# A change to a kernel

A Trainium2 kernel in raw Bass. Each change is traced through the code before it is run; then its result is given, and at the end why.

## The inputs

From the reference program:

~~~python
D_MODEL = 1024
BATCH = 1
SEQ = 512
DEPTH = 2
CHUNK = 64
HEAD_DIM = 64
ROPE_THETA = 10000.0
EPS = 1e-6
NEG_INF = -1e30
A_Q_HEADS = 8
A_KV_HEADS = 2
A_WINDOW = 128
A_WIN_CHUNKS = A_WINDOW // CHUNK
B_HEADS = 8
B_PREV_CHUNKS = 8
B_MAX_REL = 128
C_HEADS = 8
C_V_DIM = 2 * HEAD_DIM
Q_BLOCK = 128
A_Q = A_Q_HEADS * HEAD_DIM
A_KV = A_KV_HEADS * HEAD_DIM
A_W = A_Q
B_W = B_HEADS * HEAD_DIM
EVEN_IN = A_Q + 2 * A_KV + A_W + 4 * B_W
EVEN_MIX = A_W + B_W
C_QK = C_HEADS * 2 * HEAD_DIM
C_W = C_HEADS * C_V_DIM
ODD_IN = 2 * C_QK + 2 * C_W
N_EVEN = (DEPTH + 1) // 2
N_ODD = DEPTH // 2
EVEN_SIZES = (A_Q, A_KV, A_KV, A_W, B_W, B_W, B_W, B_W)
N_A_LAYERS = DEPTH // 2
N_B_LAYERS = DEPTH - N_A_LAYERS
DN_ALPHA = (2 * DEPTH) ** 0.25
DN_BETA = (8 * DEPTH) ** -0.25
SSD_EXPAND = 2
SSD_D_INNER = SSD_EXPAND * D_MODEL
SSD_HEAD_DIM = 64
SSD_N_HEADS = SSD_D_INNER // SSD_HEAD_DIM
SSD_N_GROUPS = 8
SSD_HEADS_PER_GROUP = SSD_N_HEADS // SSD_N_GROUPS
SSD_D_STATE = 128
def setup_inputs(seed=0):
    out = dict(first_inputs(seed))
    for name, value in second_inputs(seed + 1).items():
        if name != "x":
            out[name + "_2"] = value
    return out
def setup_inputs(seed=0):
    import zlib
    import numpy as np
    out = dict(_drawn_inputs(seed))
    spreads = {}
    factors = {'ev_norm': 8.0,
     'ev_a_q_norm': 8.0,
     'ev_a_k_norm': 8.0,
     'ev_a_sinks': 8.0,
     'ev_b_q_norm': 8.0,
     'ev_b_k_norm': 8.0,
     'od_norm': 3.398,
     'od_q_norm': 6.374,
     'od_k_norm': 6.62,
     'od_lambda_k1': 3.255,
     'od_lambda_k2': 5.13,
     'od_subln': 7.354,
     'ssd_conv_b_2': 50.256,
     'ssd_D_2': 27.32,
     'ssd_norm_g_2': 25.755,
     'kv_norm_g_2': 8.0,
     'kv_up_k_2': 2.795,
     'q_norm_g_2': 8.0,
     'ffn_conv_b_2': 6.657}
    for name, (base, spread) in spreads.items():
        noise = np.random.default_rng([zlib.crc32(name.encode()), seed]).standard_normal(out[name].shape)
        drawn = base * np.exp(spread * noise) if base else spread * noise
        out[name] = __import__('jax').numpy.asarray(drawn.astype(out[name].dtype))
    for name, factor in factors.items():
        out[name] = (out[name] * factor).astype(out[name].dtype)
    return out
~~~

## The kernel

This version passes the check below. Parts that the changes do not touch are left out, as marked.

~~~python
import math
from contextlib import ExitStack
from dataclasses import dataclass, field
import concourse.bass as bass
from concourse import mybir
import numpy as np
F32 = mybir.dt.float32
F32R = mybir.dt.float32r
I32 = mybir.dt.int32
ACT = mybir.ActivationFunctionType
ALU = mybir.AluOpType
AX = mybir.AxisListType
# ... lines 13 to 16 left out
NSTAGE = 3
NWR = 3
C_ID, C_ONE, C_BLK, C_PERM, C_TRI, C_CAUS = 0, 128, 256, 384, 512, 640
C_INV, C_E6, C_E5, C_SGN, C_E5S, C_L20 = range(768, 774)
C_SEL, C_COS, C_SIN = 774, 808, 1320
# ... lines 22 to 35 left out
for _n, _c in B_SIZES:
    B_OFF[_n] = _o
    _o += _c
B_N = _o
def cols(ap, k, n=128):
    return ap[:, k * n:(k + 1) * n]
# ... lines 42 to 68 stand in the diff
           "y_d": 746, "gnrm": 746, "mask": 112, "bias_s": 285, "bias_m": 112, "neg_sink": 101, "neg_g": 101,
           "sink_mn": 159, "sink_x": 159, "sums": 168, "rec": 177, "rec2": 152, "mix_c": 160, "sub_e": 160,
           "sub_a": 160, "lam_m": 216, "lam_r": 220, "lam_d": 160, "lam_o": 154, "sub_g": 142, "xs": 418, "seg": 343,
           "st0": 189, "st": 285, "dt_b": 292, "dt_o": 292, "dta": 292, "cum_n": 291, "wend_a": 291, "wend_m": 294,
           "rot": 430, "zero": 485, "w_lo": 2396, "cen": 749, "ln_cen": 749, "ln_mul": 749, "res_al": 749, "res_add": 749}
PE_DEEP, DMA_DEEP, HOP, OVERLAP = 165, 2200, 36, 90
# ... lines 75 to 77 left out
        self.ap, self.freed, self.idle = ap, [], True
class Use:
    def __init__(self, slot):
        self.slot, self.ap, self.freed, self.ready = slot, slot.ap, slot.freed, []
        slot.freed, slot.idle = [], False
    def release(self, *ends):
        self.slot.freed, self.slot.idle = list(ends), True
# ... lines 85 to 87 left out
    def release(self, *ends):
        self.ends += ends
        self.left -= 1
        if not self.left:
            self.use.release(*self.ends)
# ... lines 93 to 97 left out
def ring(aps, freed=()):
    out = Ring([Slot(a) for a in aps])
    for s in out.slots:
        s.freed = list(freed)
    return out
@dataclass
class Weight:
# ... lines 105 to 107 left out
    loaded: tuple = None
# ... lines 109 to 119 left out
    def over(self, k, step, i=None):
# ... lines 121 to 129 left out
    step: object = None
    ready: float = 0.0
class Plan:
    def __init__(self, mem, T, weights):
        self.mem, self.T = mem, T
        self.steps = {n: [] for n in STEPS}
        self.place = {k: [] for k in ENGINE}
# ... lines 137 to 142 stand in the diff
        self.slots = slots = [Slot(a) for a in mem["psum"]]
        self.pj, self.aux, self.sb = Ring(slots[0:2]), Ring([slots[2], slots[5]]), Ring(slots[3:5])
        self.at, self.ob = Ring(slots[3:6]), Ring(slots[6:8])
        self.pj3, self.ob3 = Ring(slots[0:3]), Ring(slots[5:8])
        self.tmp, self.long = ring(mem["tmp"]), ring(mem["long"])
        c = mem["const"]
# ... lines 149 to 155 left out
    def when(self, o):
# ... lines 157 to 164 left out
        if isinstance(o, Weight):
            return self.when([o.loaded, o.hi, o.lo])
        return 0.0
    def ready(self, kind, o):
        if kind in ("mm", "mm_half", "mm_tok"):
            x, kk = (o[4], o[5]) if kind == "mm_tok" else (o[3], o[4])
            done = x.half[o[5]] if kind == "mm_half" else x.t
            return max(self.when([done[kk]]), self.when(o[1]), self.when(o[0].bank.freed))
        return self.when(list(o)) + HOP
    def length(self, kind, o):
        n = o[-1] if o and isinstance(o[-1], int) else 0
        if kind == "score":
            return sum(max(n / 2.4, 100) + 14 for _ in o[1])
        if kind == "flip":
            return 109 * n
        if kind == "pv":
# ... lines 181 to 183 left out
        if kind in ("exp", "flip_a", "head_hi", "u_in"):
            return (353 if kind == "exp" else 205) + 0.82 * n
        if kind in ("mn", "flip_d", "add_b", "mix_d", "head_lo", "down_lo"):
            return 160 + 1.04 * n
        whole = LENGTHS.get(kind, LENGTH[ENGINE[kind]])
        return whole if n != 256 else whole / 2 if kind == "ones" else 170 + (whole - 170) / 2
    def put(self, kind, *o):
        name = ENGINE[kind]
        self.steps[name].append((kind, o))
        self.place[kind].append(len(self.steps[name]))
        step = (kind, len(self.place[kind]))
        t = max(self.idle[name], self.ready(kind, o)) + self.length(kind, o)
        self.idle[name] = t - (OVERLAP if name in ("act", "dve") else 0)
        self.ends[step] = t + (PE_DEEP if name == "pe" else DMA_DEEP if kind in DMA else 0)
        return step
# ... lines 199 to 202 left out
    def start(self, rank, gen, last=False):
        task = Task(rank, gen, last)
        at = next((i for i, t in enumerate(self.tasks) if t.rank > rank), len(self.tasks))
        self.tasks.insert(at, task)
        try:
            self.forward(task)
        except StopIteration:
            self.tasks.remove(task)
    def run(self, *gens):
        for rank, gen in gens:
            self.start(rank, gen)
        while any(not (t.last and gens) for t in self.tasks):
# ... lines 215 to 230 left out
            if split is not None and (best is None or split < at):
                self.split_weight(self.nsplit)
# ... lines 233 to 236 left out
            try:
                self.forward(best, self.put(*best.step))
            except StopIteration:
                self.tasks.remove(best)
    def take(self, ring):
        return Use(min((s for s in ring.slots if s.idle), key=lambda s: self.when(s.freed)))
    def taken(self, ring):
        while not ring.free():
            yield ring.free
        return self.take(ring)
    def fence(self):
        return [(k, sum(1 for q, _ in self.steps[n] if q == k)) for n in ("pe", "act", "dve", "pool")
                for k in [q for q, _ in self.steps[n] if q != "table"][-1:]]
    def load(self, m):
        src = self.weights[m]
        n = src.shape[1] if len(src.shape) == 2 else src.shape[1] * src.shape[2]
# ... lines 253 to 262 stand in the diff
        return max(used, loaded, self.idle["act"])
    def split_weight(self, m):
        for d in range(self.nload, min(m + NSTAGE, len(self.weights))):
            self.load(d)
            self.nload = d + 1
        w = self.w[m]
        over = [self.w[m - NWR].used] if m >= NWR else []
        w.hi = self.put("w_hi", w, over)
        w.lo = self.put("w_lo", w)
        self.nsplit = m + 1
        for d in range(self.nload, min(m + 1 + NSTAGE, len(self.weights))):
            self.load(d)
            self.nload = d + 1
# ... lines 276 to 280 left out
    def weight(self, src):
        n = self.ask(src)
        while self.nsplit <= n:
            yield lambda: self.nsplit > n
        return self.w[n]
    def proj_g(self, x, srcs):
        u = Unit((yield from self.taken(self.pj)))
        k0, total = 0, sum(s.shape[1] for s in srcs)
        for src in srcs:
            w = yield from self.weight(src)
            for k in range(src.shape[1]):
# ... lines 292 to 294 left out
                u.done = w.used = yield ("mm", u, w, k, x, kk, kk == 0, kk == total - 1)
# ... lines 296 to 298 left out
    def proj_wide_g(self, x, srcs, banks=None):
# ... lines 300 to 302 left out
        for part in range(len(parts)):
            for i, s in enumerate(srcs):
# ... lines 305 to 307 left out
                for k in range(k0, k0 + s[part].shape[1]):
                    while x.t[k] is None:
                        yield lambda: x.t[k] is not None
                    us[i].done = w.used = yield ("mm", us[i], w, k - k0, x, k, k == 0, False)
# ... lines 312 to 316 left out
        while len(at) < len(srcs) or min(at) < total:
# ... lines 318 to 326 left out
            us[i].done = ws[i].used = yield ("mm", us[i], ws[i], at[i] - k0, x, at[i], at[i] == 0, at[i] == total - 1)
# ... lines 328 to 330 left out
    def proj_border_g(self, x, srcs, done):
        banks = Ring(self.pj.slots + ([] if len(self.pj.slots) > 2 else [self.slots[7]]))
        ns, us, at, total = [self.ask(s) for s in srcs], [], [], srcs[0].shape[1]
        def more():
            return len(us) < len(ns) and self.nsplit > ns[len(us)] and banks.free()
# ... lines 336 to 338 left out
        while len(us) < len(ns) or any(a != [total, total] for a in at):
# ... lines 340 to 348 left out
            us[j].done = w.used = yield ("mm_half", us[j], w, k, x, k, i, k == 0, k == total - 1)
# ... lines 350 to 353 left out
    def proj_halves_g(self, x, srcs, done):
        ws = []
        for i in range(2):
            for j, parts in enumerate(srcs):
                u = Unit((yield from self.taken(self.pj)))
                kk, total = 0, sum(s.shape[1] for s in parts)
                for n, s in enumerate(parts):
# ... lines 361 to 363 left out
                    for k in range(s.shape[1]):
                        u.done = w.used = yield ("mm_half", u, w, k, x, kk, i, kk == 0, kk == total - 1)
# ... lines 366 to 368 left out
    def proj_tok_g(self, x, srcs, us):
        k0, total = 0, sum(s.shape[1] for s in srcs)
        for src in srcs:
            w = yield from self.weight(src)
            n = src.shape[2]
            for k in range(src.shape[1]):
# ... lines 375 to 377 left out
                for b in range(4):
                    us[b].done = w.used = yield ("mm_tok", us[b], w, k, n, x, kk, b, kk == 0, kk == total - 1)
            w.over = True
            k0 += src.shape[1]
    def split_g(self, src, hi, lo, ready, freed, n=512):
        a = yield ("split_hi", src, hi, ready, freed, n)
        return (yield ("split_lo", src, hi, lo, a, n))
# ... lines 385 to 387 left out
    def rms_g(self, bank, summed, srcs, toks, gain, x, freed, i=None):
# ... lines 389 to 396 left out
        for k in range(len(srcs) + 2):
            if k < len(srcs):
                v = yield from self.taken(self.tmp)
                v.ready = [(yield ("nrm", v.ap[:, cs], v.freed, srcs[k], gain(k), root, t, toks[k], n))]
# ... lines 401 to 408 left out
    def halves_g(self, src, ready, dst, parts, freed=()):
# ... lines 410 to 414 left out
        dst.ready = ends
# ... lines 416 to 431 left out
        dst.ready = his + twice + ends
# ... lines 433 to 436 left out
    def qk_prep_g(self, u, gain, rope, key, pool, done):
        s = yield from self.taken(self.tmp)
        a = yield ("qsq", s, u)
        st = yield from self.taken(self.aux)
        r = yield from self.taken(self.tmp)
        t = yield ("blk", st, s, a)
# ... lines 443 to 446 left out
        b = yield ("qk_n", g, u, gain, r, tr)
        u.bank.release(b)
        r.release(b)
        g.ready = [b]
        if rope:
            g = yield from self.rope_g(g)
        dst = yield from self.taken(pool)
        g.release(*(yield from (self.split_q_g if key == "q" else self.split_k_g)(g.ap, g.ready, dst)))
        done(dst)
# ... lines 456 to 469 stand in the diff
    def flip_g(self, blocks, n, ready, pts):
        pt = yield from self.taken(pts)
        tb = yield from self.taken(self.aux)
        t = yield ("flip", tb, blocks, ready, n)
        on = "flip_a" if self.idle["act"] < self.idle["dve"] else "flip_d"
        pt.ready = [(yield (on, pt, tb, t, 128 * n))]
        tb.release(pt.ready[0])
        return pt, t
class LayerNorm:
    def __init__(self, P, gain, bias, x=None):
        self.P, self.res, self.gain, self.bias, self.x = P, P.mem["res"], gain, bias, x
        self.kept = [[] for _ in range(8)]
        self.tok, self.c, self.after, self.squares, self.acc, self.freed = {}, {}, {}, [], None, None
    def center(self, k):
        P, x = self.P, self.res[:, k, :]
# ... lines 485 to 487 left out
        s.ready = [(yield ("csq", s.ap, s.freed, x, self.c[k], 512))]
        self.after[k] = list(s.ready)
# ... lines 490 to 508 left out
    def add(self, k, tok):
        P, res = self.P, self.res
# ... lines 511 to 518 left out
        if k == 3:
            self.pivot = yield from P.taken(Ring(P.slots[3:4]))
            self.p_used = []
            t = yield ("ones", self.pivot.ap, self.pivot.freed, self.first.ap, self.first.ready, True, True, 512)
# ... lines 523 to 530 left out
        P = self.P
# ... lines 532 to 540 left out
    def half(self, i, toks):
        P, res, cs = self.P, self.res, HALF[i]
        part = lambda b: b.ap[:, cs]
        acc, shift, pivot, d = part(self.acc), part(self.shift), part(self.pivot), part(self.d)
        acc_t, shift_t, c, after = list(self.acc_t), list(self.shift_t), dict(self.c), {}
# ... lines 546 to 561 left out
        tm = yield ("ones", part(mean), mean.freed, shift, shift_t, True, True, 256)
        self.shift.release(tm)
        ts = yield ("ones", part(sq), sq.freed, acc, acc_t, True, True, 256)
# ... lines 565 to 591 left out
    def store(self, i, j):
        if j % 2:
            self.P.put("out", i, j - 1, [kept[-1] for kept in self.kept[j - 1:j + 1]])
class SquareNorm:
    def __init__(self, P, gain, x):
        self.P, self.res, self.gain, self.x, self.acc, self.freed = P, P.mem["res"], gain, x, None, None
        self.toks = [None] * 8
    def add(self, k, tok):
        P = self.P
        self.toks[k] = tok
        s = yield from P.taken(P.tmp)
        s.ready = [(yield ("sq", s.ap, s.freed, self.res[:, k, :], tok, 512))]
# ... lines 604 to 613 left out
    def half(self, i, toks):
        P, cs = self.P, HALF[i]
# ... lines 616 to 626 left out
        t = yield ("ones", part(bank), bank.freed, acc, acc_t, True, True, 256)
# ... lines 628 to 631 left out
        self.P, self.res, self.x, self.freed = P, P.mem["res"], x, freed
# ... lines 633 to 645 left out
def outputs(P, y, srcs, evac, norm, third=lambda: [], wide=3, halves=1, begin=None):
# ... lines 647 to 669 left out
        norm.freed = P.fence()
# ... lines 671 to 676 left out
    yield from P.proj_halves_g(y, [srcs(j) for j in range(k0, 8)], lambda i, j, u: P.start(2, post_half(i, j, u)))
# ... lines 678 to 685 left out
class Gates:
    def __init__(self, P, sg, over):
        self.P, self.sg, self.over = P, sg, over
        self.raw, self.t, self.early = {}, [None] * 8, 0
        self.beside = {5: [4], 6: [5], 7: [6, 7]}
    def first(self, j, u):
        if not self.early:
            self.P.put("table", "silu_and_others", [])
# ... lines 694 to 696 left out
        if None not in self.t[0:4]:
            self.P.put("table", "natural_log_exp_and_others", [])
    def bring(self, j, u):
        self.raw[j] = yield ("gate_in", self.sg[:, j, :], u, self.over)
        u.bank.release(self.raw[j])
        if j % 2:
            P = self.P
            P.put("table", "silu_and_others", [])
            for i in (j - 1, j):
                self.t[i] = P.put("gate_s", self.sg[:, i, :], self.raw[i])
            P.put("table", "natural_log_exp_and_others", [])
class Halves:
    def __init__(self, P, n):
        self.P, self.n, self.small = P, n, n <= 256
    def banks(self):
        P, n = self.P, self.n
# ... lines 713 to 730 left out
    def freed(self, uses):
        return [u.freed for u in uses]
def even_layer(P, norm):
# ... lines 734 to 737 left out
    for _, _, l0, l1 in mem["kz"]:
        P.zeroed = [P.put("zero", z) for z in (l0[64:128, :], l1[0:64, :])]
    P.put("table", "natural_log_exp_and_others", [])
    x = Acts(H, L, 8)
    gates = Gates(P, mem["e_sg"], [])
    def first_norm(i):
# ... lines 744 to 755 left out
        bank = yield from P.taken(P.aux)
        t = yield ("ones", bank.ap[:, cs], bank.freed, acc.ap[:, cs], [t, P.pload], True, True, 256)
# ... lines 758 to 763 left out
    qs, ks = ring(mem["qz"]), ring(mem["kz"])
    rl, pr, pts = ring(mem["small"]), ring(mem["pr"]), ring(mem["e_pt"])
    got = {}
    negsink = lambda fb: mem["bro"][:, B_OFF["sink"] + fb:B_OFF["sink"] + fb + 5:4]
    def bias():
        for n in ("a_qn", "b_qn"):
            tgain.append((yield ("neg_g", P.V(n), P.pload)))
        for h in range(8):
            t = yield ("bias_s", bt[:, h, :], P.B("t256", h), P.bload)
            tb.append((yield ("bias_m", bt[0:64, h, 192:256], t)))
            if h == 0:
                tneg.append((yield ("neg_sink", P.B("sink", 0, 8), P.later)))
# ... lines 776 to 781 left out
    def va_post(u):
# ... lines 783 to 785 left out
        bank = yield from P.taken(P.aux)
        t = yield ("va_t", bank, vf, t)
        vf.release(t)
        tv.append((yield ("va_out", va, bank, t)))
        bank.release(tv[-1])
    def vb_post(b, u):
        t = yield ("v_in", vb[:, b, :], u, [])
        u.bank.release(t)
        tv.append(t)
    def stream():
        yield from P.proj_border_g(x, [w[j] for j in range(3)], lambda j, u: P.start(4, gates.first(j, u)))
# ... lines 797 to 807 left out
        for fb in range(1, 8):
# ... lines 809 to 813 left out
            for j in gates.beside.get(fb, ()):
                u = yield from P.proj_g(x, [w[j]])
                P.start(5, gates.bring(j, u))
        rt.extend((yield from outputs(P, y, lambda j: [T["e_out"][j]], evac, norm, third, halves=2)))
    def finish(fb, ob, mn, sm, ends):
# ... lines 819 to 830 left out
        f = yield ("feat", ob, o, t)
# ... lines 832 to 839 left out
    def back(fb, i, kb0, halves, tiles, ob, mn, sm, ends):
        nb = halves.n // 128
        for hs in ([(0, 1)] if halves.small else [(0,), (1,)]):
# ... lines 843 to 848 left out
            for at, hh in enumerate(hs):
                vs = [va[:, kb0 + b, hh * 64:hh * 64 + 64] if fb < 4 else
                      vb[:, kb0 + b, (2 * fb - 8 + hh) * 64:(2 * fb - 7 + hh) * 64] for b in range(nb)]
                t = yield ("pv", ob, (2 * i + hh) * 64, 64, [pt.ready, tv],
# ... lines 853 to 857 left out
    def attend():
        while len(tv) < 5 or len(tb) < 8:
            yield lambda: len(tv) == 5 and len(tb) == 8
        for fb in range(8):
# ... lines 862 to 868 left out
            for i in range(4):
# ... lines 870 to 874 left out
                for hh in range(2):
                    t.append((yield ("score", g.s[:, hh, :], [(q.ap[hh], k.ap[hh]), (q.ap[hh], k.ap[2 + hh])], i, kb0,
# ... lines 877 to 912 left out
def odd_layer(P, x, rt, parts, freed, over):
# ... lines 914 to 922 left out
    for j in range(2):
        lq, lk = (mem["lqk"][:, 128 * j + o:128 * j + o + 64] for o in (0, 64))
        t = P.put("lam_m", lq, lk, P.lload)
        t = P.put("lam_r", lam[:, j:j + 1], lq, t)
        tl.append(P.put("lam_e", lam[:, j:j + 1], t))
    t = P.put("lam_d", lam, tl)
    tlam = P.put("lam_o", lam, t)
    tsub = P.put("sub_g", P.V("subln"), P.pload)
    tgain = P.put("neg_g", P.V("od_qn"), P.pload)
    qs, ks, rl, rs, pr, pts = (ring(mem[n], over) for n in ("qz", "kz", "small", "r8", "o_pr", "o_pt"))
# ... lines 933 to 940 left out
    def v_post(b, half, u):
        t = yield ("v_in", v[:, b, half * 512:(half + 1) * 512], u, over)
        u.bank.release(t)
        tv.append(t)
    def stream():
        yield from P.proj_border_g(x, [w[j] for j in range(3)], lambda j, u: P.start(4, gates.first(j, u)))
# ... lines 947 to 956 left out
        for h in range(1, 8):
            yield from prep(h, 8 + h, "od_qn", "q", qs)
            u = yield from prep(h, 16 + h, "od_kn", "k", ks)
            for j in gates.beside.get(h, ()):
                u = yield from P.proj_g(x, [w[j]])
                P.start(5, gates.bring(j, u))
        freed.append(u.done)
        yield from outputs(P, y, lambda j: [T["o_out"][j]], evac, parts, third)
    def finish(h, ob, mn, sm, rr, to):
# ... lines 966 to 980 left out
        f = yield ("feat", ob, o, [t2, ends])
# ... lines 982 to 989 left out
    def back(h, i, g, ready, ob, mn, sm, rr, to):
# ... lines 991 to 993 left out
        t = yield ("pv", ob, i * 128, 128, [pt.ready, tv], [cols(pt.ap, b) for b in range(nb)],
# ... lines 995 to 999 left out
    def attend():
        while len(tv) < 8:
            yield lambda: len(tv) == 8
        for h in range(8):
# ... lines 1004 to 1009 left out
            for i in range(4):
# ... lines 1011 to 1014 left out
                for a in range(2):
                    t.append((yield ("score", g.s[:, a, :], [(q.ap[a], k.ap[a]), (q.ap[a], k.ap[2 + a])], i, 0,
# ... lines 1017 to 1051 left out
def ssd(P, x, norm, over):
# ... lines 1053 to 1055 left out
    pj2, P.pj = P.pj, P.pj3
    tmps = P.tmp
    spare = tmps.slots[2:]
    P.tmp = Ring(tmps.slots[0:2])
# ... lines 1060 to 1062 left out
    def steps(u):
# ... lines 1064 to 1067 left out
        t = yield ("dt_t", bank, s1, t)
# ... lines 1069 to 1079 left out
    def decay():
        cb = yield from P.taken(P.at)
        t = yield ("cumsum", cb, dta, dec["dta"])
# ... lines 1083 to 1094 left out
    xr, zr = ring(mem["s_xbc"], old), ring(mem["s_z"], old)
    one = {n: ring([mem[n]], old) for n in ("s_bt", "s_xdt", "s_xw", "s_st", "s_u")}
    one["s_cbm"] = ring([blocks(spare[0].ap, 128)], old)
    seg, ec = ring([s.ap for s in spare[1:4]], old), ring([s.ap for s in spare[4:7]], old)
# ... lines 1099 to 1110 left out
    def zsilu(G):
        G.gate_t += [P.put("zsilu", G.z.ap[:, j, :], G.z_t[j]) for j in range(2)]
    def last_gates():
        while 7 not in got or None in got[7].z_t:
            yield lambda: 7 in got and None not in got[7].z_t
        P.put("table", "silu_and_others", [])
        zsilu(got[7])
        P.put("table", "natural_log_exp_and_others", [])
    def scan(g):
# ... lines 1120 to 1124 left out
        P.put("table", "silu_and_others", [])
        x_t = [P.put("xsilu", X[:, j, :], G.x_t[j]) for j in (2, 3, 0, 1)]
        if g:
            zsilu(got[g - 1])
        P.put("table", "natural_log_exp_and_others", [])
# ... lines 1130 to 1134 left out
        t = yield ("bc_t", tb, X, x_t)
# ... lines 1136 to 1220 left out
    def group_norm(g, y2):
# ... lines 1222 to 1229 left out
        t = yield ("ones", bank.ap, bank.freed, ss[0].ap, [t], True, True, 512)
# ... lines 1231 to 1280 left out
    P.pj = pj2
def ffn(P, layer, x, kept, norm, over):
# ... lines 1283 to 1286 left out
    pj2, P.pj = P.pj, Ring([P.slots[i] for i in (0, 1, 7, 3)])
    at, halves, gated = y.t, {}, []
    wc = lambda tap, c: P.V("fw", (layer * 3 + tap) * 44 + c)
    def post(c, u):
# ... lines 1291 to 1296 left out
        if c == j:
            if not gated:
                P.put("table", "silu_and_others", [])
            t = yield ("fsilu", a, t)
            gated.append(t)
            if len(gated) == 22:
                P.put("table", "natural_log_exp_and_others", [])
        a.ready = [t]
# ... lines 1305 to 1322 left out
        yield from outputs(P, y, down, evac, norm, wide=1)
    evac = lambda j, u, cs: ("res_al", res[:, j, cs], u, cs, [kept[j], x.t[j]])
    P.run((8, stream()))
    P.pj = pj2
def rotation(P):
    ti, tp, tf = (yield from P.taken(P.tmp)), (yield from P.taken(P.tmp)), (yield from P.taken(P.tmp))
    pi32, ang, kf = ti.ap.bitcast(I32), tp.ap, tf.ap
    ld = P.put("pos_in", pi32, ti.freed)
# ... lines 1331 to 1336 left out
    for off, quarter in ((C_SIN, 0.0), (C_COS, 0.25)):
        dst = P.c(off, 512)
        t = yield ("rot", "turns", kf, ang, quarter, [tang, tf.freed, P.rope_used] + tabs)
# ... lines 1340 to 1350 left out
    t1 = yield ("sine", P.c(C_SIN, 512), tabs)
    t2 = yield ("sine", P.c(C_COS, 512), tabs)
    t1 = yield ("rot", "times", P.c(C_SIN, 512), P.c(C_SIN, 512), P.c(C_SGN, 1), [t1])
    P.rope_ready = [t1, t2]
def mla(P, x, kept, norm, over):
# ... lines 1356 to 1363 left out
        dst.ready = [(yield ("lat", dst, u, over))]
        u.bank.release(*dst.ready)
    def latent(us, gain, c, freed):
        bank = yield from P.taken(P.aux)
        for k, u in enumerate(us):
# ... lines 1369 to 1372 left out
            t = yield ("ones", bank.ap, bank.freed, s.ap, q, k == 0, k == len(us) - 1, 512)
            s.release(t)
        yield from P.rms_g(bank, t, [u.ap for u in us], [u.ready for u in us], lambda k: P.V(gain, k), c, freed)
    v = mem["m_v"]
    tv = []
    def v_post(b, half, u):
        t = yield ("v_in" if b % 2 else "v_a", v[:, b, half * 512:(half + 1) * 512], u, over)
# ... lines 1380 to 1388 left out
    kr.freed = [over]
# ... lines 1390 to 1392 left out
    def k_turn():
        while not g.ready:
            yield lambda: g.ready
        turned = yield from P.rope_g(g)
        turned.release(*(yield from P.split_one_g(turned.ap, turned.ready, kr)))
# ... lines 1398 to 1408 left out
        q.ready = [t]
        u.bank.release(t)
        got["q"][h] = q
    def r_post(h, u):
        c = yield from P.taken(P.tmp)
        c.ready = [(yield ("q_in", c, u, -scale))]
        u.bank.release(c.ready[0])
        turned = yield from P.rope_g(c)
        r = yield from P.taken(rings["m_qr"])
        r0, r1 = r.ap
        turned.release(*(yield from P.halves_g(turned.ap, turned.ready, r, [(up, r0[up, :], r0[down, :]),
                                                                           (down, r1[down, :], r1[up, :])])))
        got["r"][h // 2] = r
    def stream():
# ... lines 1423 to 1430 left out
        for n in ("m_qn", "m_kn", "m_qr", "small", "m_p", "m_pt"):
            rings[n] = ring(mem[n], [over, u.done])
# ... lines 1433 to 1449 left out
    def finish(h, ob, mn, sm, to):
# ... lines 1451 to 1455 left out
        f = yield ("feat", ob, o, t)
# ... lines 1457 to 1459 left out
    def back(h, i, p, n, e, ob, mn, sm, to):
# ... lines 1461 to 1463 left out
        t = yield ("pv", ob, i * 128, 128, [pt.ready, tv], [cols(pt.ap, b) for b in range(nb)],
# ... lines 1465 to 1469 left out
    def attend():
        for h in range(8):
# ... lines 1472 to 1479 left out
            for i in range(4):
# ... lines 1481 to 1483 left out
                t = yield ("score", S, [(qh, kh), (ql, kh), (qh, kl), (qrot, krh), (qrot, krl)], i, 0, s.freed,
# ... lines 1485 to 1505 left out
def order(mem, T, weights):
    P = Plan(mem, T, weights)
    P.pload = [P.put("const_in"), P.put("vec_in")]
    P.xload = ([], [])
    for i in range(2):
        for k in range(2):
            t = P.put(f"x_in{2 * i + k}", i, k)
            P.xload[i].extend([t] * 4)
        if i == 0:
            for m in range(min(NSTAGE, len(weights))):
                P.load(m)
                P.nload = m + 1
    P.later = [P.put("bro_in"), P.put("table_in")]
    P.rope_ready = P.later
    P.lload = [P.put("lqk_in")]
    P.bload = [P.put("bias_in"), P.later]
# ... lines 1522 to 1525 left out
    x2, freed = acts(), []
# ... lines 1527 to 1540 left out
class Lane:
    def __init__(self, e, P, S):
        self.e, self.P, self.S, self.seen = e, P, S, {}
    def wait_ge(self, step):
        if isinstance(step, list):
            for s in step:
                self.wait_ge(s)
        elif step is not None:
# ... lines 1549 to 1555 stand in the diff
def pe_program(e, P, S):
    pe = Lane(e, P, S)
    ident, ones = P.c(C_ID), P.c(C_ONE)
    for kind, o in P.steps["pe"]:
        if kind == "mm":
            u, w, k, x, kk, first, last = o
# ... lines 1562 to 1569 left out
            e.matmul(u.bank.ap, lo, x.h[:, kk, :], start=False, stop=last).then_inc(S["mm"], 1)
        elif kind == "mm_half":
# ... lines 1572 to 1581 left out
            e.matmul(out, lo, x.h[:, kk, part], start=False, stop=last,
                     skip_group_check=True).then_inc(S["mm_half"], 1)
        elif kind == "mm_tok":
# ... lines 1585 to 1594 left out
            e.matmul(out, x.l[:, kk, toks], hi, start=False, stop=last).then_inc(S["mm_tok"], 1)
        elif kind == "ones":
            out, freed, x, ready, first, last, n = o
            if first:
                pe.wait_ge(freed)
            pe.wait_ge(ready)
            e.matmul(out, ones, x, start=first, stop=last, skip_group_check=True).then_inc(S["ones"], 1)
        elif kind == "blk":
            st, s, squared = o
# ... lines 1604 to 1614 stand in the diff
            pe.wait_ge(ready)
            for j, (q, k) in enumerate(passes):
                t = e.matmul(out, q[:, i * 128:i * 128 + 128], k[:, kb0 * 128:kb0 * 128 + n], start=(j == 0),
                             stop=(j == len(passes) - 1))
            t.then_inc(S["score"], 1)
        elif kind == "flip":
# ... lines 1621 to 1625 left out
            t.then_inc(S["flip"], 1)
        elif kind == "pv":
# ... lines 1628 to 1633 left out
            t.then_inc(S["pv"], 1)
        elif kind == "feat":
# ... lines 1636 to 1639 left out
            t.then_inc(S["feat"], 1)
        elif kind == "va_t":
# ... lines 1642 to 1646 left out
            t.then_inc(S["va_t"], 1)
        elif kind == "dt_t":
# ... lines 1649 to 1654 left out
            t.then_inc(S["dt_t"], 1)
        elif kind == "cumsum":
# ... lines 1657 to 1661 left out
            e.matmul(cb.ap[:, 128:256], ones, flat, start=True, stop=True).then_inc(S["cumsum"], 1)
        elif kind == "bc_t":
# ... lines 1664 to 1668 left out
            t.then_inc(S["bc_t"], 1)
# ... lines 1670 to 1722 left out
def act_program(e, P, S):
# ... lines 1724 to 1726 left out
    for kind, o in P.steps["act"]:
        if kind == "table":
# ... lines 1729 to 1731 left out
        elif kind == "w_hi":
            w, over = o
            act.wait_ge(w.loaded)
            act.wait_ge(over)
            e.activation(P.mem["wh"][w.m % NWR][:, 0:w.n], P.mem["stage"][w.m % NSTAGE][:, 0:w.n],
# ... lines 1737 to 1868 left out
        elif kind == "a_exp":
            alog, loaded = o
            act.wait_ge(loaded)
# ... lines 1872 to 1943 left out
def dve_program(e, P, S):
    dve = Lane(e, P, S)
    for kind, o in P.steps["dve"]:
        if kind == "nrm":
# ... lines 1948 to 1951 left out
            e.scalar_tensor_tensor(x, src, gain, r, ALU.mult, ALU.mult).then_inc(S["nrm"], 1)
        elif kind == "split_lo":
            src, hi, lo, rounded, n = o
            dve.wait_ge(rounded)
            e.tensor_tensor(lo, src, hi.bitcast(F32), ALU.subtract).then_inc(S["split_lo"], 1)
        elif kind == "v_in":
# ... lines 1958 to 1960 left out
            e.tensor_copy(dst, u.bank.ap).then_inc(S["v_in"], 1)
        elif kind == "va_out":
            va, bank, ready = o
            dve.wait_ge(ready)
            e.tensor_copy(va, blocks(bank.ap, 128)).then_inc(S["va_out"], 1)
        elif kind == "bias_s":
            bt, far, loaded = o
            dve.wait_ge(loaded)
            e.tensor_scalar(bt, bt, far, -1.0, ALU.subtract, ALU.mult).then_inc(S["bias_s"], 1)
        elif kind == "bias_m":
            bt, scaled = o
            dve.wait_ge(scaled)
            e.memset(bt, FAR).then_inc(S["bias_m"], 1)
        elif kind == "neg_sink":
            sink, loaded = o
            dve.wait_ge(loaded)
            e.tensor_scalar(sink, sink, -1.0, None, ALU.mult).then_inc(S["neg_sink"], 1)
        elif kind == "neg_g":
            gain, loaded = o
            dve.wait_ge(loaded)
            e.tensor_scalar(gain, gain, -0.125, None, ALU.mult).then_inc(S["neg_g"], 1)
        elif kind == "qk_n":
            dst, u, (gain, gain_ready), r, rooted = o
            dve.wait_ge(gain_ready)
            dve.wait_ge(rooted)
# ... lines 1986 to 1997 stand in the diff
            dve.wait_ge(cos_part)
            e.tensor_tensor(dst.ap, dst.ap, x.ap, ALU.add).then_inc(S["rope_add"], 1)
        elif kind == "mask":
            s, scored = o
            dve.wait_ge(scored)
# ... lines 2003 to 2037 left out
        elif kind == "o_n":
# ... lines 2039 to 2041 left out
            e.tensor_tensor(blocks(out.ap, n), blocks(ob.ap, n),
                            r.unsqueeze(2).to_broadcast([128, 512 // n, n]), ALU.mult).then_inc(S["o_n"], 1)
        elif kind == "y_g":
            y, ob, gain, gate, turned, ready = o
            dve.wait_ge(turned)
            dve.wait_ge(ready)
            dve.freed(y)
            if gain is None:
                e.tensor_tensor(y.ap, ob.ap, gate, ALU.mult).then_inc(S["y_g"], 1)
            else:
                e.scalar_tensor_tensor(y.ap, ob.ap, gain, gate, ALU.mult, ALU.mult).then_inc(S["y_g"], 1)
# ... lines 2053 to 2062 left out
        elif kind == "lam_m":
            lq, lk, loaded = o
            dve.wait_ge(loaded)
            e.tensor_tensor(lq, lq, lk, ALU.mult).then_inc(S["lam_m"], 1)
# ... lines 2067 to 2078 left out
        elif kind == "sub_g":
            gain, loaded = o
            dve.wait_ge(loaded)
            e.tensor_scalar(gain, gain, 1.0 - LAMBDA_INIT, None, ALU.mult).then_inc(S["sub_g"], 1)
        elif kind == "sub_e":
            out, total, eps, ready = o
            dve.wait_ge(ready)
            e.scalar_tensor_tensor(out, total, eps, total, ALU.mult, ALU.mult).then_inc(S["sub_e"], 1)
# ... lines 2087 to 2094 left out
        elif kind == "mix_c":
            c, total, lam, inverted = o
            dve.wait_ge(inverted)
            e.scalar_tensor_tensor(c, total, c, lam[:, 3:4], ALU.mult, ALU.mult).then_inc(S["mix_c"], 1)
        elif kind == "mix_d":
            p, p2, c, ready, n = o
            dve.wait_ge(ready)
            e.scalar_tensor_tensor(p, p2, c, p, ALU.mult, ALU.add).then_inc(S["mix_d"], 1)
        elif kind == "tap":
            v, u, weight, sh, ready = o
            dve.wait_ge(ready)
            e.scalar_tensor_tensor(v[:, sh:], u.bank.ap[:, 0:SEQ - sh], weight, v[:, sh:], ALU.mult,
                                   ALU.add).then_inc(S["tap"], 1)
        elif kind == "xs":
            dst, at, tb, hh, scale, turned, scale_ready = o
            dve.wait_ge(turned)
# ... lines 2111 to 2113 left out
            e.tensor_tensor(dst.ap[:, :, at * 64:(at + 1) * 64], src[:, :, hh, :],
                            scale.unsqueeze(2).to_broadcast([128, 4, 64]), ALU.mult).then_inc(S["xs"], 1)
        elif kind == "cbm":
# ... lines 2117 to 2119 left out
            e.tensor_tensor(cbm.ap, blocks(bank.ap, 128), P.c(C_TRI).unsqueeze(1).to_broadcast([128, 4, 128]),
                            ALU.mult).then_inc(S["cbm"], 1)
# ... lines 2122 to 2127 left out
        elif kind == "seg_m":
# ... lines 2129 to 2131 left out
            e.tensor_tensor(sg.ap, sg.ap, cbm.ap.rearrange("p a b -> p (a b)"), ALU.mult).then_inc(S["seg_m"], 1)
# ... lines 2133 to 2137 left out
        elif kind == "st":
# ... lines 2139 to 2142 left out
            e.scalar_tensor_tensor(st.ap[:, at(c)], st.ap[:, at(c - 1)], cc.ap[:, c * 128 + 127:c * 128 + 128],
                                   us.ap[:, at(c)], ALU.mult, ALU.add).then_inc(S["st"], 1)
        elif kind == "cc_m":
# ... lines 2146 to 2149 left out
            e.tensor_tensor(cc.ap, cc.ap, X[:, 3, :], ALU.mult).then_inc(S["cc_m"], 1)
        elif kind == "y_d":
# ... lines 2152 to 2155 left out
            e.scalar_tensor_tensor(yg.ap, x, skip, yb.ap, ALU.mult, ALU.add).then_inc(S["y_d"], 1)
        elif kind == "y_z":
# ... lines 2158 to 2160 left out
            e.tensor_tensor(yg.ap, yg.ap, z, ALU.mult).then_inc(S["y_z"], 1)
# ... lines 2162 to 2166 left out
        elif kind == "gnrm":
# ... lines 2168 to 2170 left out
            e.scalar_tensor_tensor(yg, yg, gain, r, ALU.mult, ALU.mult).then_inc(S["gnrm"], 1)
# ... lines 2172 to 2185 left out
        elif kind == "dta":
# ... lines 2187 to 2189 left out
            e.scalar_tensor_tensor(dta, dt, -1.0, P.B("alog", 0, 32).unsqueeze(1).to_broadcast([128, 4, 32]),
                                   ALU.mult, ALU.mult).then_inc(S["dta"], 1)
        elif kind == "cum_n":
            cum, cb, summed = o
            dve.wait_ge(summed)
            e.tensor_scalar(cum.rearrange("p a b -> p (a b)"), cb.ap[:, 0:128], -1.0, None,
                            ALU.mult).then_inc(S["cum_n"], 1)
# ... lines 2197 to 2205 left out
        elif kind == "wend_m":
# ... lines 2207 to 2209 left out
            e.tensor_tensor(flat(wend), flat(wend), flat(dt), ALU.mult).then_inc(S["wend_m"], 1)
# ... lines 2211 to 2214 left out
        elif kind == "res_al":
# ... lines 2216 to 2218 left out
            e.scalar_tensor_tensor(res, res, ALPHA, u.bank.ap[:, part], ALU.mult, ALU.add).then_inc(S["res_al"], 1)
        elif kind == "var":
# ... lines 2221 to 2223 left out
            e.scalar_tensor_tensor(d, sq, 1.0 / 1024, d, ALU.mult, ALU.subtract).then_inc(S["var"], 1)
        elif kind == "ln_cen":
# ... lines 2226 to 2229 left out
            e.scalar_tensor_tensor(x, mean, -1.0 / 1024, x, ALU.mult, ALU.add).then_inc(S["ln_cen"], 1)
        elif kind == "ln_mul":
# ... lines 2232 to 2234 left out
            e.tensor_tensor(x, x, r, ALU.mult).then_inc(S["ln_mul"], 1)
# ... lines 2236 to 2239 left out
        elif kind == "cen":
# ... lines 2241 to 2244 left out
            e.scalar_tensor_tensor(x, pivot, -1.0 / 512, x, ALU.mult, ALU.add).then_inc(S["cen"], 1)
# ... lines 2246 to 2257 left out
        elif kind == "ftap":
            a, u, weight, sh, ready = o
            dve.wait_ge(ready)
            e.scalar_tensor_tensor(a.ap[:, sh:], u.bank.ap[:, 0:SEQ - sh], weight, a.ap[:, sh:], ALU.mult,
                                   ALU.add).then_inc(S["ftap"], 1)
        elif kind == "fmul":
# ... lines 2264 to 2266 left out
            e.tensor_tensor(a, a, b, ALU.mult).then_inc(S["fmul"], 1)
# ... lines 2268 to 2274 left out
        elif kind == "down_lo":
            src, hi, lo, rounded, scale, n = o
            dve.wait_ge(rounded)
            e.scalar_tensor_tensor(lo, src, scale, hi.bitcast(F32), ALU.mult, ALU.subtract).then_inc(S["down_lo"], 1)
        elif kind == "rot":
# ... lines 2280 to 2283 left out
            elif what == "times":
                e.tensor_scalar(out, args[0], args[1], None, ALU.mult).then_inc(S["rot"], 1)
            elif what == "turns":
                e.tensor_scalar(out, args[0], 1.0 / (2 * math.pi), args[1], ALU.mult, ALU.add).then_inc(S["rot"], 1)
            elif what == "less":
                e.scalar_tensor_tensor(out, args[0], args[1], args[2], ALU.mult, ALU.add).then_inc(S["rot"], 1)
# ... lines 2290 to 2293 left out
def pool_program(e, P, S):
    pool = Lane(e, P, S)
    for kind, o in P.steps["pool"]:
        if kind == "w_lo":
            w, = o
            pool.wait_ge(w.hi)
            e.tensor_tensor(P.mem["wl"][w.m % NWR][:, 0:w.n], P.mem["stage"][w.m % NSTAGE][:, 0:w.n],
                            P.mem["wh"][w.m % NWR][:, 0:w.n].bitcast(F32), ALU.subtract).then_inc(S["w_lo"], 1)
        elif kind == "rope_c":
            dst, g, ready, table = o
            pool.wait_ge(ready)
# ... lines 2305 to 2310 stand in the diff
    for kind, o in P.steps["sp"]:
        if kind[:4] == "w_in":
            w, over = o
            dst = mem["stage"][w.m % NSTAGE][:, 0:w.n]
            if len(w.src.shape) == 3:
                dst = dst.rearrange("p (a b) -> p a b", a=w.src.shape[1])
            sp.wait_ge(over)
# ... lines 2318 to 2321 left out
            e.dma_start(mem["res"][:, part[0], part[1]], T["x"][:, part[0], part[1]]).then_inc(S[kind], 16)
        elif kind == "bro_in":
            e.dma_start(mem["bro"], T["bro"]).then_inc(S["bro_in"], 16)
        elif kind == "table_in":
            e.dma_start(mem["const"][:, C_COS:C_N], T["const"][:, C_COS:C_N]).then_inc(S["table_in"], 16)
        elif kind == "bias_in":
# ... lines 2328 to 2333 stand in the diff
            e.dma_start(dst, T["pos"]).then_inc(S["pos_in"], 16)
        elif kind == "out":
            i, k, kept = o
            sp.wait_ge(kept)
            e.dma_start(P.out[:, k:k + 2, HALF[i]], mem["res"][:, k:k + 2, HALF[i]]).then_inc(S["out"], 16)
    sp.wait_ge(("out", 8))
def build(nc, T, out):
    with ExitStack() as ctx:
        sem = lambda n: ctx.enter_context(nc.semaphore(n))
        S = {kind: sem("s_" + kind) for kind in ENGINE if kind != "table"}
# ... lines 2344 to 2364 left out
        mem["stage"] = [at(f"st{i}", o + i * 4 * K, [128, 1024]) for i in range(NSTAGE)]
        o += NSTAGE * 4 * K
        mem["const"] = at("const", o, [128, C_N])
        mem["s_ct"] = at("s_ct", o + 4 * C_SIN, [128, 512], F32R)
# ... lines 2369 to 2429 left out
        P = order(mem, T, order(mem, T, []).seen)
        P.out = out
# ... lines 2432 to 2447 left out
def constants():
# ... lines 2449 to 2453 left out
    c[:, C_PERM:C_PERM + 128] = (p[:, None] == (p ^ 32)[None, :])
# ... lines 2455 to 2460 left out
    c[:, C_SIN:C_SIN + 512] = np.sin(ang) * sign[:, None]
# ... lines 2462 to 2540 left out
~~~

## The check

Each version is built for the chip and then run in the instruction-level simulator with its race detector on. The run must end, and the outputs must be finite and agree with the reference within bounds. A version can fail by a data race, a semaphore race, a deadlock, NaN or inf, wrong values, a read of memory that it has not written, or a refusal by the build. The simulator fills memory that was never written with NaN and refuses most reads of bytes that still belong to an earlier tile.

## Change 1, to the kernel above

~~~diff
--- before.py
+++ after.py
@@ -42,27 +42,27 @@
 def blocks(ap, n):
     return ap.rearrange("p (a b) -> p a b", b=n)
 STEPS = {
-    "pe": ("mm", "mm_half", "mm_tok", "ones", "blk", "perm", "score", "flip", "pv", "feat", "va_t", "dt_t", "cumsum",
+    "pe": ("mm", "mm_half", "mm_tok", "ones", "blk", "score", "flip", "pv", "feat", "va_t", "dt_t", "cumsum",
            "bc_t", "x_t", "cb", "u_mm", "cum_t", "cum_b", "y_mm"),
     "act": ("w_hi", "table", "sq", "ln", "rs", "split_hi", "gate", "va_in", "qsq", "exp", "sink", "flip_a",
             "sub_sq", "lam_e", "conv0", "z_in", "xsilu", "zsilu", "bt", "u_in", "cc_e", "sg_e", "dt_in", "dt_abs",
             "dt_e", "dt_ln", "a_exp", "ct_hi", "sel", "wend_e", "gsq", "gln", "grs", "msq", "ln_out", "ln_hi", "csq",
             "f0", "fsilu", "sine", "lat", "q_in", "v_a", "head_hi", "gate_in", "gate_s"),
-    "dve": ("nrm", "split_lo", "v_in", "va_out", "bias_s", "bias_m", "neg_sink", "neg_g", "qk_n", "rope_s", "rope_add",
+    "dve": ("nrm", "split_lo", "v_in", "va_out", "bias_s", "bias_m", "neg_sink", "neg_g", "qk_n", "rope_add",
             "mask", "add_b", "mn", "sink_mn", "flip_d", "sink_x", "sums", "rec", "o_n", "y_g", "res_add", "acc",
             "lam_m", "lam_r", "lam_d", "lam_o", "sub_g", "sub_e", "sub_a", "rec2", "mix_c", "mix_d", "tap", "xs",
             "cbm", "seg", "seg_m", "st0", "st", "cc_m", "y_d", "y_z", "gadd", "gnrm", "dt_b", "dt_o", "dta", "cum_n", "ct_lo",
             "wend_a", "wend_m", "x8", "res_al", "var", "ln_cen", "ln_mul", "ln_lo", "cen", "shift", "first", "ftap",
             "fmul", "rot", "zero", "head_lo", "down_lo"),
-    "pool": ("w_lo", "rope_c"),
+    "pool": ("w_lo", "rope_c", "rope_s"),
     "sp": ("w_in0", "w_in1", "w_in2", "x_in0", "x_in1", "x_in2", "x_in3", "bro_in", "table_in", "bias_in", "lqk_in",
-           "pos_in", "out"),
+           "pos_in", "out", "turn0", "turn1"),
     "actq": ("const_in", "vec_in"),
 }
 ENGINE = {kind: name for name, kinds in STEPS.items() for kind in kinds}
 DMA = set(STEPS["sp"]) | set(STEPS["actq"])
 LENGTH = {"pe": 440, "act": 620, "dve": 692, "pool": 1280, "sp": 1300, "actq": 1300}
-LENGTHS = {"mm": 681, "mm_half": 362, "mm_tok": 681, "ones": 857, "blk": 857, "perm": 857, "cumsum": 960, "bc_t": 330, "dt_t": 270,
+LENGTHS = {"mm": 681, "mm_half": 362, "mm_tok": 681, "ones": 857, "blk": 857, "turn0": 2000, "turn1": 2000, "cumsum": 960, "bc_t": 330, "dt_t": 270,
            "cb": 896, "cum_b": 240, "cum_t": 900, "sel": 210, "y_mm": 1750, "w_hi": 1048, "table": 1283, "conv0": 778, "f0": 778, "ln": 680,
            "exp": 0, "lam_e": 204, "sub_sq": 570, "sink": 283, "ln_out": 803, "dt_abs": 309, "dt_e": 309,
            "dt_ln": 309, "a_exp": 213, "wend_e": 311, "bt": 480, "nrm": 747, "qk_n": 750, "tap": 749, "ftap": 749,
@@ -137,6 +137,7 @@
         self.weights, self.seen = weights, []
         self.w = []
         self.nsplit = self.nload = 0
+        self.turns = ring(["turn0", "turn1"])
         self.idle = {n: 0.0 for n in STEPS} | {"sp": 1200.0, "actq": 700.0}
         self.ends = {}
         self.tasks = []
@@ -253,10 +254,14 @@
         w = Weight(m, src, n)
         self.w.append(w)
         over = [self.w[m - NSTAGE].hi, self.w[m - NSTAGE].lo] if m >= NSTAGE else self.xload[0] if m else []
-        w.loaded = self.put(f"w_in{m % NSTAGE}", w, over)
+        def bring():
+            w.loaded = yield (f"w_in{m % NSTAGE}", w, over)
+        self.start(0, bring(), True)
     def next_split(self):
         m = self.nsplit
         if m >= len(self.weights) or (m >= NWR and not self.w[m - NWR].over):
+            return None
+        if m < self.nload and self.w[m].loaded is None:
             return None
         used = self.when(self.w[m - NWR].used) if m >= NWR else 0.0
         loaded = self.when(self.w[m].loaded) if m < len(self.w) else 0.0
@@ -456,14 +461,14 @@
     def rope_g(self, g):
         x = yield from self.taken(self.tmp)
         dst = yield from self.taken(self.tmp)
-        rp = yield from self.taken(self.aux)
-        t = yield ("perm", rp, g, g.ready)
+        way = yield from self.taken(self.turns)
+        t = yield (way.ap, x, g, g.ready, [x.freed, way.freed])
         b2 = yield ("rope_c", dst, g, g.ready, self.rope_ready)
-        b1 = yield ("rope_s", x, rp, t, self.rope_ready)
-        rp.release(b1)
+        b1 = yield ("rope_s", x, t, self.rope_ready)
+        way.release(b1)
         b3 = yield ("rope_add", dst, x, b1, b2)
         x.release(b3)
-        g.release(t, b2)
+        g.release(b2, b1)
         dst.ready = [b3]
         self.rope_used = [b1, b2]
         return dst
@@ -1549,7 +1554,7 @@
             kind, n = step
             of, place = (kind, n) if kind in DMA else (ENGINE[kind], self.P.place[kind][n - 1])
             if place > self.seen.get(of, 0):
-                self.e.wait_ge(self.S[kind], 16 * n if kind in DMA else n)
+                self.e.wait_ge(self.S[kind], (64 if kind[:4] == "turn" else 16) * n if kind in DMA else n)
                 self.seen[of] = place
     def freed(self, use):
         self.wait_ge(use.freed)
@@ -1604,11 +1609,6 @@
             pe.freed(st)
             pe.wait_ge(squared)
             e.matmul(st.ap, P.c(C_BLK), s.ap, start=True, stop=True).then_inc(S["blk"], 1)
-        elif kind == "perm":
-            rp, g, ready = o
-            pe.freed(rp)
-            pe.wait_ge(ready)
-            e.matmul(rp.ap, P.c(C_PERM), g.ap, start=True, stop=True).then_inc(S["perm"], 1)
         elif kind == "score":
             out, passes, i, kb0, freed, ready, n = o
             pe.wait_ge(freed)
@@ -1986,12 +1986,6 @@
             dve.wait_ge(u.done)
             dve.freed(dst)
             e.scalar_tensor_tensor(dst.ap, u.bank.ap, gain, r.ap, ALU.mult, ALU.mult).then_inc(S["qk_n"], 1)
-        elif kind == "rope_s":
-            x, rp, permuted, table = o
-            dve.wait_ge(permuted)
-            dve.wait_ge(table)
-            dve.freed(x)
-            e.tensor_tensor(x.ap, rp.ap, P.c(C_SIN, 512), ALU.mult).then_inc(S["rope_s"], 1)
         elif kind == "rope_add":
             dst, x, sin_part, cos_part = o
             dve.wait_ge(sin_part)
@@ -2305,6 +2299,11 @@
             pool.wait_ge(table)
             pool.freed(dst)
             e.tensor_tensor(dst.ap, g.ap, P.c(C_COS, 512), ALU.mult).then_inc(S["rope_c"], 1)
+        elif kind == "rope_s":
+            x, turned, table = o
+            pool.wait_ge(turned)
+            pool.wait_ge(table)
+            e.tensor_tensor(x.ap, x.ap, P.c(C_SIN, 512), ALU.mult).then_inc(S["rope_s"], 1)
 def sp_program(e, P, S):
     sp = Lane(e, P, S)
     mem, T = P.mem, P.T
@@ -2328,6 +2327,12 @@
             e.dma_start(mem["e_bias"], T["bias"]).then_inc(S["bias_in"], 16)
         elif kind == "lqk_in":
             e.dma_start(mem["lqk"], T["lqk"]).then_inc(S["lqk_in"], 16)
+        elif kind[:4] == "turn":
+            x, g, ready, freed = o
+            sp.wait_ge(ready)
+            sp.wait_ge(freed)
+            for r in range(0, 128, 32):
+                e.dma_start(x.ap[r ^ 32:(r ^ 32) + 32, :], g.ap[r:r + 32, :]).then_inc(S[kind], 16)
         elif kind == "pos_in":
             dst, freed = o
             sp.wait_ge(freed)
~~~

### Trace

1. The hunks in order.
 - The `STEPS` tuples drop `perm`, move `rope_s` from dve to pool, and add `turn0`/`turn1` to sp. Semaphores are built from `ENGINE`, so the net growth is one.
 - `LENGTHS` loses `perm` and gains the two turns. This feeds the planner only.
 - `Plan.__init__` gains `self.turns`, a two-slot ring of the strings `turn0` and `turn1`.
 - `load` now makes the `w_in` step through a rank 0 task. `next_split` returns None while a load already asked for has `loaded` None.
 - `rope_g` takes a turn slot instead of an aux PSUM bank, moves g to x by DMA, and multiplies x in place on pool.
 - `Lane.wait_ge` uses 64 per turn step.
 - The PE `perm` and DVE `rope_s` branches go. A pool `rope_s` branch and an sp `turn` branch appear.

2. Kind names. `way.ap` is the slot's string, so the yielded tuple starts with `turn0` or `turn1`. `put` finds `ENGINE["turn0"]` as sp and `DMA` contains it, since `DMA` is built from `STEPS["sp"]`. The operands are `(x, g, ready, freed)`, and the sp branch unpacks four. Pool unpacks `x, turned, table`, and the yield gives `x, t, self.rope_ready`. `kind[:4] == "turn"` catches only those two names. The arity and the names agree.

3. Does the DMA make the same permutation as the matmul? The constant is `p[:, None] == (p ^ 32)[None, :]`, so output row m is g row m^32. The loop has r = 0, 32, 64, 96 and writes rows 32, 0, 96, 64, each 32 rows from `g.ap[r:r + 32, :]`. Row 5 of g lands in row 37 of x, and row 100 lands in row 68. This matches. The four destinations cover 128 partitions once each, with no overlap. Partition steps sit in dim 0 only. Both sides are SBUF: pool's `rope_c` already reads g, and the Trainium skill says pool cannot read PSUM. The declarations of the tmp tensors are left out; x and g serve as ordinary float operands.

4. Semaphore arithmetic. Each of the four DMAs increments by 16, so one turn step adds 64. The first use of turn0 is awaited at 64, the second at 128, the tenth at 640. In `(64 if kind[:4] == "turn" else 16) * n if kind in DMA else n` the multiplication binds inside the outer conditional, so `w_in` keeps 16*n and compute kinds keep n.

 The Trainium skill's DMA page warns that DMAs sharing a semaphore make intermediate counts meaningless. Here the four share one, but the wait is for the full sum of all issued, so every part has landed.

5. Can use n+1 of turn0 add counts before the waiter of use n has passed? The slot is released with `way.release(b1)`, b1 being `rope_s`, which waits for the turn. The next user passes `way.freed` in its list, and sp does `sp.wait_ge(freed)` before `dma_start`. Use n+1 is thus issued only after `rope_s` n has completed, which is after its wait on 64n. Three ropes in flight would need a third slot, and `taken(self.turns)` makes the third hold back. This closes the semaphore question.

6. The x buffer. The removed DVE branch had `dve.freed(x)`, so who waits now? `x.freed` is in the turn's freed list and sp waits for it before writing. Pool then waits `turned`, multiplies x in place, and DVE's `rope_add` waits b1 before reading. x is released with b3. The chain is whole.

7. The g buffer. The old release was `(t, b2)`; the new one is `(b2, b1)`. The DMA reading g is ordered before b1 by `pool.wait_ge(turned)`, and b2 covers the read by `rope_c`. sp waits `g.ready` before reading. A next writer of g follows b1 and so the DMA.

8. Wait elision in `rope_add`. b1 and b2 are now both pool steps. After waiting b1, `seen["pool"]` holds b1's place, so the wait on b2 is skipped. Is b2 earlier? The generator yields `rope_c` before `rope_s`, so its place is lower. The GPSIMD page says each Q7 core starts instruction N+1 only after its share of N, and completion needs all eight cores. Completion of b1 therefore implies b2. The page's warning concerns a pool instruction reading another core's partitions. `rope_s` reads x, written by DMA and awaited, and its lanes stay in place. Closed.

9. Sin table. Pool reads `P.c(C_SIN, 512)` after `rope_ready`. Later `rotation` rewrites it and waits `rope_used`. If two ropes interleave, `rope_used` may name one whose b1 is not the last. The rewrite by `rot` runs on DVE, after the other rope's `rope_add`, and that instruction waited its own b1. `s_ct` lies over the same bytes; its freeing list is in left-out lines. `fence` includes the last pool step, so `rope_s` is covered wherever a fence is used.

10. The loads as tasks. The danger is `w_hi` being placed while its load is not yet in the sp list. In the real pass `order` starts loads 0, 1, 2, so nload = 3 and nsplit = 0. `next_split` for m = 0 returns None until `w[0].loaded` is set. After splitting 0, load 3 starts with `over` = hi and lo of weight 0, both set just above. With m = 10, nload is 13. At the end nload stays at `len(weights)`, above m. So m < nload always holds, and the guard always applies. Load m+3 needs the split of m, which needs load m, so the counts of each `w_in` kind follow m.

11. Does the closure bind rightly? `w`, `m` and `over` are locals of one `load` call, so each task keeps its own. `w.loaded` is set when the generator resumes; StopIteration then removes the task. `last=True` only lets a `run` end with loads pending, and the next run still has them; a weight that is used cannot be split before its load is placed.

12. Start order. `x_in2`, `x_in3`, `bro_in` and the rest are now placed before any weight load. Their waits do not name weights. This alters time only.

13. The first pass, `order(mem, T, [])`, supplies only `seen`. There m may equal nload, so a `w_hi` may be placed with `loaded` None. `wait_ge` ignores None, and `when` already meets an unset hi and lo. That pass emits nothing. How `ask` matches the recorded order to the real pass is left out, so a difference in asking order cannot be checked.

14. Deadlock. sp blocks on `ready` and `freed` in list order, and pool's `w_lo` may queue behind a `rope_s`. Every step in the real pass is placed only after the steps it waits for, loads included by step 10. The plan is then one topological order, and in-order queues cannot form a cycle. In the planner, a rope holding a turn slot only places steps and takes nothing further, so the ring drains.

15. Legality. The pool multiply has three SBUF operands of [128, 512]. The DMAs are plain copies on sp with 2 KiB rows, well under the descriptor limit. No space is added, and PSUM demand falls.

16. Weighing. The riskiest new access is the turn DMA into x under a semaphore reused by later turns. It is closed by `sp.wait_ge(freed)` with `way.freed` holding the previous `rope_s`, and by the factor 64. The deferred load is closed by `self.w[m].loaded is None`. The residue is the unseen `ask` and scheduler lines. The forecast is a pass.

Verdict before the run: it passes the check (chance of passing: 84 in 100).

### Result

The version passed the check.

## Why change 1 passed

A near version failed with a semaphore race:

~~~text
SemaphoreRace: SP (I-18818) increments semaphore 247:s_turn1 from 320 to 336 and is not ordered after Pool (I-17991)'s wait for it >= 320, which can be met by SP (I-18802) (incremented it to 272), SP (I-18803) (incremented it to 288), SP (I-18804) (incremented it to 304), SP (I-18805) (incremented it to 320) and also by SP (I-18803) (incremented it to 288), SP (I-18804) (incremented it to 304), SP (I-18805) (incremented it to 320) and this update: on hardware the wait may pass after either.
~~~

From that version to this one:

~~~diff
--- before.py
+++ after.py
@@ -137,6 +137,6 @@
         self.weights, self.seen = weights, []
         self.w = []
-        self.nsplit = self.nload = self.nturn = 0
-        self.turned = [[], []]
+        self.nsplit = self.nload = 0
+        self.turns = ring(["turn0", "turn1"])
         self.idle = {n: 0.0 for n in STEPS} | {"sp": 1200.0, "actq": 700.0}
         self.ends = {}
@@ -255,8 +255,12 @@
         self.w.append(w)
         over = [self.w[m - NSTAGE].hi, self.w[m - NSTAGE].lo] if m >= NSTAGE else self.xload[0] if m else []
-        w.loaded = self.put(f"w_in{m % NSTAGE}", w, over)
+        def bring():
+            w.loaded = yield (f"w_in{m % NSTAGE}", w, over)
+        self.start(0, bring(), True)
     def next_split(self):
         m = self.nsplit
         if m >= len(self.weights) or (m >= NWR and not self.w[m - NWR].over):
+            return None
+        if m < self.nload and self.w[m].loaded is None:
             return None
         used = self.when(self.w[m - NWR].used) if m >= NWR else 0.0
@@ -458,9 +462,9 @@
         x = yield from self.taken(self.tmp)
         dst = yield from self.taken(self.tmp)
-        k, self.nturn = self.nturn % 2, self.nturn + 1
-        t = yield (("turn0", "turn1")[k], x, g, g.ready, [x.freed, self.turned[k]])
+        way = yield from self.taken(self.turns)
+        t = yield (way.ap, x, g, g.ready, [x.freed, way.freed])
         b2 = yield ("rope_c", dst, g, g.ready, self.rope_ready)
         b1 = yield ("rope_s", x, t, self.rope_ready)
-        self.turned[k] = [b1]
+        way.release(b1)
         b3 = yield ("rope_add", dst, x, b1, b2)
         x.release(b3)
~~~

The risky place is the reuse of each turn semaphore. One turn adds 4 × 16 = 64 in parts, so a wait for 64n is sound only if turn n+1 is issued after that wait has passed or after all the increments that the wait counts. The skill page on DMA gives this rule: two DMAs in flight on one semaphore can fill each other's count.

Here `way = yield from self.taken(self.turns)` keeps the slot until `way.release(b1)`, after `rope_s` is placed. `way.freed` then names that `rope_s`, and `sp.wait_ge(freed)` precedes the next `dma_start`.

The near version chose k by a counter and read `self.turned[k]` while building the turn. Ropes are interleaved generators. A rope two turns later could read the list before the earlier one reached `self.turned[k] = [b1]`, and so carry a stale step.

The message shows this. Pool waits for 320 = 5 × 64, the fifth use of `s_turn1`, and SP's 320 to 336 starts the sixth, unordered after that wait. The Pool wait is likely the one of the fifth turn's `rope_s`; the message does not name the kind. Partial counts of the sixth could stand in for a missing part of the fifth, so `rope_s` could read unfinished rows. A chip run was not run.

The trace in hindsight. The forecast was right. Step 5 decided it: it asked whether use n+1 can add counts early, and closed that with `way.release(b1)` and `sp.wait_ge(freed)`. The near version differs in the first: its equivalent, `self.turned[k] = [b1]`, could come too late for the next turn's list. Step 4 supplied the partial-count warning and the factor 64. Recounted: 64, 128 and 640 for uses one, two and ten; rows 5 to 37 and 100 to 68; nload 13 at m = 10. Step 13, on `ask` and the first pass, and the table rewrite in step 9 rested partly on left-out lines; the pass shows that neither fails in this simulated program. The message confirms the hazard that step 5 tested.

To carry over. When several interleaved generators share a DMA semaphore, check that the slot is held from choosing it until its waiter is placed. A "last user" list read earlier can be stale and leave the next increment unordered after the wait.
